# A change to a kernel

A Trainium2 kernel in raw Bass. Each change is traced through the code before it is run; then its result is given, and at the end why.

## The inputs

From the reference program:

~~~python
D_MODEL = 1024
BATCH = 1
SEQ = 1024
DEPTH = 1
DEC_BATCH = 8
DEC_SEQ = 1
PAST_LEN = 1024
PAGE_SIZE = 128
N_ADA = 6
EPS = 1e-6
NEG_INF = -1e30
ROPE_THETA = 500000.0
MLA_HEADS = 8
Q_LORA = 256
KV_LORA = 128
QK_NOPE = 64
QK_ROPE = 32
QK_DIM = QK_NOPE + QK_ROPE
V_HEAD = 64
LAT_DIM = KV_LORA + QK_ROPE
Q_BLOCK = 128
DIL_GROUPS = ((128, 1), (512, 4), (2048, 16))
N_DIL_GROUPS = 3
DIL_HEADS = 4
DIL_HEAD_DIM = 128
ROT_DIM = DIL_HEAD_DIM // 4
PEER_HEADS = 8
N_KEYS = 128
N_EXPERTS = N_KEYS * N_KEYS
PK_DIM = 256
PK_HALF = PK_DIM // 2
PEER_TOPK = 16
PEER_BLOCK = 256
O_KVL = Q_LORA
O_KR = O_KVL + KV_LORA
O_DIL = O_KR + QK_ROPE
O_GATE = O_DIL + 3 * N_DIL_GROUPS * DIL_HEADS * DIL_HEAD_DIM
IN_COLS = O_GATE + 2 * D_MODEL
MLA_OUT = MLA_HEADS * V_HEAD
DIL_OUT = DIL_HEADS * DIL_HEAD_DIM
kernel_name = 'hybrid_mla_dilated_peer_step'
~~~

The reference program's inputs, by name, type and shape:

~~~text
x_prompt: float32 [1, 1024, 1024]
x_sample: float32 [8, 1, 1024]
c_prompt: float32 [1, 1024]
c_sample: float32 [8, 1024]
cache_latent: float32 [1, 80, 128, 160]
state_dil0: float32 [1, 8, 128, 2, 4, 128]
state_dil1: float32 [1, 8, 512, 2, 4, 128]
state_dil2: float32 [1, 8, 1024, 2, 4, 128]
page_table: int32 [8, 8]
norm_mix_g: float32 [1, 1024]
norm_ffn_g: float32 [1, 1024]
w_ada: float32 [1, 1024, 6144]
b_ada: float32 [1, 6144]
w_in: float32 [1, 1024, 7072]
g_q_lora: float32 [1, 256]
g_kv_lora: float32 [1, 128]
w_uq: float32 [1, 256, 8, 96]
w_uk: float32 [1, 128, 8, 64]
w_uv: float32 [1, 128, 8, 64]
g_mla_qn: float32 [1, 96]
g_mla_kn: float32 [1, 96]
g_dil_qn: float32 [1, 128]
g_dil_kn: float32 [1, 128]
w_branch_mla: float32 [1, 512, 1024]
w_branch_dil: float32 [1, 512, 1024]
w_out: float32 [1, 1024, 1024]
w_pq: float32 [1, 1024, 2048]
sub_keys: float32 [1, 8, 2, 128, 128]
expert_u: float32 [1, 16384, 1024]
expert_v: float32 [1, 16384, 1024]
~~~

## The kernel

This version passes the check below. Parts that the changes do not touch are left out, as marked.

~~~python
from contextlib import ExitStack
import concourse.bass as bass
import numpy as np
from concourse import mybir
F32 = mybir.dt.float32
F32R = mybir.dt.float32r
I32 = mybir.dt.int32
U32 = mybir.dt.uint32
ACT = mybir.ActivationFunctionType
ALU = mybir.AluOpType
AX = mybir.AxisListType
P = 128
D = 1024
KD = D // P
# ... lines 15 to 26 left out
LAT = KVL + ROPE
# ... lines 28 to 32 left out
PAGE, NPAGE, PAST = 128, 8, 1024
# ... lines 34 to 40 left out
class Steps:
    def __init__(self, sem):
        self.sem, self.n, self.off = sem, 0, None
    def value(self):
        return self.n if self.off is None else self.off + self.n
    def __call__(self, eng, ins):
        ins.then_inc(self.sem, 1)
        self.n += 1
        eng.wait_ge(self.sem, self.value())
# ... lines 50 to 55 left out
class Turn:
    def __init__(self, by=1):
        self.by, self.n = by, {}
    def take(self, eng, sem, times=1):
        self.n[sem.name] = self.n.get(sem.name, 0) + self.by * times
        eng.wait_ge(sem, self.n[sem.name])
# ... lines 62 to 70 left out
class Core:
    def __init__(self):
        self.stage_sems = []
    def sem(self, name):
        self.stage_sems.append(self.nc.alloc_semaphore(name))
        return self.stage_sems[-1]
# ... lines 77 to 80 left out
def setup(nc, c, ctx, IN, OUT):
    def sem(name):
        return ctx.enter_context(nc.semaphore(name))
    def sb(name, shape, dt=F32):
        return ctx.enter_context(nc.sbuf_tensor(name, shape, dt))
    c.nc, c.IN, c.OUT = nc, IN, OUT
    c.psum = ctx.enter_context(nc.psum_tensor("banks", [P, 8, 512], F32))
    c.ps = [c.psum[:, i] for i in range(8)]
    c.vstep = Steps(sem("vector_step"))
    c.astep = Steps(sem("scalar_step"))
# ... lines 91 to 120 left out
        ins = pe.matmul(bank[:, 0:CH], c.ones[:, :], sq[:, k, :], start=(k == 0), stop=(k == n - 1))
# ... lines 122 to 131 left out
def stage_ada(c):
    nc, IN = c.nc, c.IN
    SL = 4
    with ExitStack() as ctx:
        sb = lambda name, shape: ctx.enter_context(nc.sbuf_tensor(name, shape, F32))
# ... lines 137 to 140 left out
        w_in = [c.sem(f"ada_w_in{j}") for j in range(SL)]
        c_in, small_in, silu, mm = c.sem("ada_c_in"), c.sem("ada_small_in"), c.sem("ada_silu"), c.sem("ada_mm")
        sig_done, ones_done = c.sem("ada_sig"), c.sem("ada_ones")
# ... lines 144 to 146 left out
        with nc.Block() as block:
            @block.sync
            def _(sp):
                sp.dma_start(cT[:], IN["cT"]).then_inc(c_in, 16)
                for j in range(SL):
                    sp.dma_start(w[j][:], IN["w_ada"][j]).then_inc(w_in[j], 16)
                with sp.Fori(1, turns) as i:
                    for j in range(SL):
                        sp.wait_ge(mm, (i - 1) * SL + j + 1)
                        sp.dma_start(w[j][:], IN["w_ada"][bass.ds(i * SL + j, 1)]
                                     .rearrange("o p k n -> (o p) k n")).then_inc(w_in[j], 16)
            @block.scalar
            def _(act):
                for dst, src in ((bT, "b_adaT"), (c.gT, "gainsT"), (c.rows, "row_gains"), (c.ident, "ident"),
                                 (c.rot, "rot"), (c.masks, "masks"), (c.iota, "iota")):
                    act.dma_start(dst[:], IN[src]).then_inc(small_in, 16)
# ... lines 163 to 165 left out
            def _(dve):
# ... lines 167 to 173 left out
                for r, w, scale in ((R_QN, QK, MSCALE), (R_DQ, DE, DSCALE)):
                    dve.tensor_scalar(c.rows[:, r:r + w], c.rows[:, r:r + w], scale, None, ALU.mult)
                gain_scale(dve, c, 0)
            @block.tensor
            def _(pe):
                pe.wait_ge(silu, 1)
                with pe.Fori(0, turns) as i:
                    for j in range(SL):
                        pe.wait_ge(w_in[j], i * 16 + 16)
                        for k in range(KD):
                            ins = pe.matmul(out[:, bass.ds((i * SL + j) * (1 + NSA), 1 + NSA)], w[j][:, k, :],
                                            sc[:, k, :], start=(k == 0), stop=(k == KD - 1))
                        ins.then_inc(mm, 1)
def stage_norm(c, name, src, n, into=None):
    nc = c.nc
    with ExitStack() as ctx:
        sb = lambda t, shape: ctx.enter_context(nc.sbuf_tensor(f"{name}_{t}", shape, F32))
# ... lines 191 to 195 left out
        s = {t: c.sem(f"{name}_{t}") for t in ("sq", "sum", "root", "inv", "xn", "h", "h_sample")}
        x_in = [c.sem(f"{name}_x_in{k}") for k in range(KD)]
        gs, sh = c.gs[:, n], c.mod[:, 3 * n]
        h = into or c.hT
        with nc.Block() as block:
# ... lines 201 to 205 left out
            def _(act):
                for k in range(KD):
                    act.wait_ge(x_in[k], 16)
                    if k >= 2:
                        act.wait_ge(s["sum"], k - 1)
                    act.activation(sq[k % 2][:], x[:, k], ACT.Square).then_inc(s["sq"], 1)
                act.wait_ge(s["sum"], KD)
                for i in range(NCH):
                    act.activation(root[:, i * CH:(i + 1) * CH], c.ps[i][:, 0:CH], ACT.Sqrt,
                                   scale=1.0 / D, bias=c.eps[:]).then_inc(s["root"], 1)
# ... lines 216 to 221 left out
            def _(pe):
                for k in range(KD):
# ... lines 224 to 227 left out
                    ins.then_inc(s["sum"], 1)
# ... lines 229 to 262 left out
    ins = dve.tensor_tensor(out[:, :, RH:2 * RH], t[2], t[3], ALU.add)
# ... lines 264 to 267 left out
def stage_mla_project(c):
    nc, IN, OUT = c.nc, c.IN, c.OUT
    HB = MH // 2
    with ExitStack() as ctx:
        sb = lambda t, shape: ctx.enter_context(nc.sbuf_tensor("mp_" + t, shape, F32))
# ... lines 273 to 292 left out
        s = {t: c.sem("mp_" + t) for t in names}
        lat_out = [s["lat_out"], c.sem("mp_lat_out1")]
        A, B, KV, TR, KN, V, X0, X1 = c.ps
# ... lines 296 to 298 left out
        with nc.Block() as block:
            @block.sync
            def _(sp):
                for m in range(2):
                    sp.dma_start(w_q[:, m], IN["w_q"][m]).then_inc(s["w_in"], 16)
                for dst, src in ((w_kv, "w_kv"), (w_uq, "w_uq"), (w_uk, "w_uk"), (w_uv, "w_uv")):
                    sp.dma_start(dst[:], IN[src]).then_inc(s["w_in"], 16)
# ... lines 306 to 312 left out
            def _(pe):
# ... lines 314 to 327 left out
                def project(t):
# ... lines 329 to 332 left out
                    for half, bank in ((0, A), (1, B)):
                        for k in range(2):
                            ins = pe.matmul(bank[0:n, 0:HB * QK], zq[:, k, t0:t0 + n],
                                            w_uq[:, k, half * HB * QK:(half + 1) * HB * QK],
# ... lines 337 to 342 left out
                def turn_heads(t, x, mm, copied, fin):
                    n = TILES[t][1]
                    pe.wait_ge(fin, t + 1)
                    for half, bank in ((0, X0), (1, X1)):
                        if fin is s["q_fin"]:
                            pe.wait_ge(s["kT_copy"], 2 * t + half + 1)
                        elif t:
                            pe.wait_ge(s["qT_copy"], 2 * t - 1 + half)
                        for h in range(HB):
                            ins = pe.transpose(bank[0:QK, h * P:h * P + n], x[0:n, half * HB + h, :],
# ... lines 353 to 371 left out
            def _(act):
# ... lines 373 to 385 left out
                for t, (t0, n) in enumerate(TILES):
                    if t:
                        act.wait_ge(s["qT_mm"], 2 * t)
                    for half, bank in ((0, A), (1, B)):
                        act.wait_ge(s["q_mm"], 2 * t + half + 1)
                        hs = slice(half * HB, (half + 1) * HB)
                        src = bank[0:n, 0:HB * QK].rearrange("p (h d) -> p h d", d=QK)
                        act.activation(qs[0:n, hs, :], src, ACT.Copy).then_inc(s["q_copy"], 1)
                        if t and half == 0:
# ... lines 395 to 426 left out
                    for half, bank in ((0, X0), (1, X1)):
                        act.wait_ge(s["kT_mm"], 2 * t + half + 1)
                        dst = c.KT[:, :, t0:t0 + n] if n == P else c.KTs
                        act.activation(dst[:, half * HB:(half + 1) * HB, :],
# ... lines 431 to 433 left out
            def _(dve):
# ... lines 435 to 445 left out
                for t, (t0, n) in enumerate(TILES):
# ... lines 447 to 452 left out
                    dve.scalar_tensor_tensor(out=L[0:n, 0:KVL], in0=L[0:n, 0:KVL], scalar=one[0:n, 2:3],
                                             in1=c.rows[0:n, R_KVL:R_KVL + KVL], op0=ALU.mult,
                                             op1=ALU.mult).then_inc(s["lat"], 1)
                    c.vstep(dve, dve.tensor_tensor(krr[0:n, 0], L[0:n, KVL:LAT],
                                                   c.rows[0:n, R_KN + NOPE:R_KN + QK], ALU.mult))
                    rotate(dve, c, krr[0:n], krr[0:n], c.rot[:, 0, t], tmp)
                    normed_rows(dve, c, qs[0:n], ss_q[0:n], root_q[0:n], inv_q[0:n],
                                c.rows[:, R_QN:R_QN + QK], QK, s["q_root"], tn, None)
# ... lines 461 to 466 left out
                    normed_rows(dve, c, kn, ss_k[0:n], root_k[0:n], inv_k[0:n],
                                c.rows[:, R_KN:R_KN + NOPE], NOPE, s["k_root"], tn, None)
# ... lines 469 to 471 left out
                    for half, bank in ((0, X0), (1, X1)):
                        dve.wait_ge(s["qT_mm"], 2 * t + half + 1)
                        dst = c.QT[:, :, t0:t0 + n] if n == P else c.QTs
                        dve.tensor_copy(dst[:, half * HB:(half + 1) * HB, :],
# ... lines 476 to 479 left out
def stage_attention(c, name, heads, width, QT, KT, V, span, finish, normed):
# ... lines 481 to 483 left out
    U = len(units)
# ... lines 485 to 489 left out
    ends = [max(i for i, g in enumerate(turns) if g[0] == u) + 1 for u in range(U)]
    kd = QT.shape[0]
    with ExitStack() as ctx:
        sb = lambda t, shape: ctx.enter_context(nc.sbuf_tensor(f"{name}_{t}", shape, F32))
# ... lines 494 to 497 left out
        s = {t: c.sem(f"{name}_{t}") for t in "mm nmax exp turn copy pv out tile".split()}
        S = [c.ps[0:2], c.ps[2:4]]
# ... lines 500 to 511 left out
        def values(pe, u):
            b, h = units[u]
            k0, nb, _, _ = span(b)
            pe.wait_ge(s["copy"], ends[u])
# ... lines 516 to 521 left out
        with nc.Block() as block:
# ... lines 523 to 547 left out
            def _(act):
                def exps(u):
# ... lines 550 to 552 left out
                    if u >= 2:
                        act.wait_ge(s["turn"], ends[u - 2])
# ... lines 555 to 582 left out
            def _(dve):
                def maxima(u):
# ... lines 585 to 590 left out
                    at = (m0 % 4) * P
                    w = mask.shape[1]
                    c.vstep(dve, dve.tensor_tensor(bank[:, at:at + w], bank[:, at:at + w], mask, ALU.add))
# ... lines 594 to 633 left out
class TurnOutput:
    per_tile = 1
    def __init__(self, c, dst):
        self.c, self.dst = c, dst
        self.used, self.copied = c.sem("mo_turned"), c.sem("mo_copied")
# ... lines 639 to 657 left out
def stage_mla_sample(c):
    nc, IN = c.nc, c.IN
# ... lines 660 to 663 left out
    with ExitStack() as ctx:
        sb = lambda t, shape, dt=F32: ctx.enter_context(nc.sbuf_tensor("ms_" + t, shape, dt))
        table = sb("page_table", [1, NSA * NPAGE], I32)
        rows = sb("rows", [P, NSA * NPAGE, LAT])
# ... lines 668 to 689 left out
        s = {t: c.sem("ms_" + t) for t in ("w_in table prep qw kr tr trc kn sq red sc root inv invt invc new nmax "
                                           "exp norm pt ptc ctx ctxc out zero").split()}
        pages_in = [c.sem(f"ms_pages{b}") for b in range(NSA)]
        S = c.ps[6:8]
        with nc.Block() as block:
            @block.sync
            def _(sp):
                sp.dma_start(table[:], IN["page_table"]).then_inc(s["table"], 16)
                sp.wait_ge(s["table"], 16)
                for b in range(NSA):
                    with sp.Fori(b * NPAGE, (b + 1) * NPAGE) as i:
                        page = sp.value_load(table[0:1, bass.ds(i, 1)], min_val=0, max_val=IN["cache"].shape[0] - 1)
                        sp.dma_start(rows[:, bass.ds(i, 1), :].rearrange("p o d -> p (o d)"),
                                     IN["cache"][bass.ds(page, 1)].rearrange("o p d -> (o p) d"))\
                          .then_inc(pages_in[b], 16)
            @block.tensor
            def _(pe):
# ... lines 707 to 712 left out
                def turn(q):
                    b, half = divmod(q, 2)
                    if half == 0:
# ... lines 716 to 719 left out
                    for j in range(HALF):
                        pe.transpose(c.ps[q % 2][:, j * P:(j + 1) * P], rows[:, q * HALF + j, 0:KVL], c.ident[:, :])
                    for j in range(HALF):
                        ins = pe.transpose(c.ps[2 + q % 2][0:ROPE, j * P:(j + 1) * P],
                                           krr[b % 2][:, half * HALF + j, :], c.ident[:, :])
                    ins.then_inc(s["tr"], 1)
                turn(0)
                for q in range(NQ):
                    b, half = divmod(q, 2)
# ... lines 729 to 738 left out
                    pe.matmul(S[half][0:R, :], qwz[:, b * R:(b + 1) * R], cT[q % 2][:, :],
                              start=(b == 0), stop=False)
                    pe.matmul(S[half][0:R, :], qrz[:, b * R:(b + 1) * R], krT[q % 2][:, :],
# ... lines 742 to 757 left out
                for b in range(NSA):
                    for j in range(NPAGE):
                        last = b == NSA - 1 and j == NPAGE - 1
                        ins = pe.matmul(c.ps[3][:, b:R:NSA], rows[:, b * NPAGE + j, 0:KVL], pT[:, j, b:R:NSA],
# ... lines 762 to 770 left out
            def _(act):
                for dst, src in ((w_ukT, "w_ukT"), (w_uk, "w_uk"), (w_uv, "w_uv"), (diag, "diag")):
                    act.dma_start(dst[:], IN[src]).then_inc(s["w_in"], 16)
# ... lines 774 to 801 left out
            def _(dve):
# ... lines 803 to 814 left out
                def rope_keys(b):
# ... lines 816 to 819 left out
                    kr = rows[:, pg, KVL:LAT]
                    gain = c.rows[:, R_KN + NOPE:R_KN + QK].unsqueeze(1).to_broadcast([P, NPAGE, ROPE])
# ... lines 822 to 863 left out
def stage_dilated_project(c, g, w, wh, wl, sb):
    nc, IN, OUT = c.nc, c.IN, c.OUT
    NB = len(TILES)
    if True:
# ... lines 868 to 871 left out
        s = {t: c.sem(f"dp{g}_{t}") for t in
             "h_hi h_lo w_hi w_lo mm zcopy zsq ss root fin tr trc vcopy k_out v_out".split()}
        w_in = [c.sem(f"dp{g}_w{i}") for i in range(3)]
        k_out = [c.sem(f"dp{g}_k_out{i}") for i in range(3)]
# ... lines 876 to 885 left out
        def stored(v):
            return 16 * sum(len(z_stores(x)) for x in range(v % 3, v + 1, 3))
# ... lines 888 to 903 left out
        with nc.Block() as block:
            @block.gpsimd
            def _(pool):
                for ch in range(1 if g else 0, 3):
                    if ch == 2:
                        pool.wait_ge(s["mm"], NB)
                    pool.dma_start(w[ch % 2][:], IN["w_dil"][ch * NG + g]).then_inc(w_in[ch], 16)
            @block.sync
            def _(sp):
                for v in range(n_norm):
# ... lines 914 to 916 left out
                    for rows, dst in lots:
                        sp.dma_start(dst, z[v % 3][rows].rearrange("p h d -> p (h d)")).then_inc(k_out[v % 3], 16)
                count = 0
                for b in range(NB):
# ... lines 921 to 923 left out
                    for rows, dst in lots:
                        src = c.dV[rows, b, :] if b < NB - 1 else c.dvs[:, g, :]
# ... lines 926 to 997 left out
            def _(dve):
                tn = Turn()
                low_parts(dve, 0)
                for v in range(n_norm):
# ... lines 1002 to 1005 left out
                    gain = c.rows[:, R_DQ:R_DQ + DE] if ch == 0 else c.rows[:, R_DK:R_DK + DE]
# ... lines 1007 to 1017 left out
class StoreOutput:
    def __init__(self, c, g, w):
        self.c, self.g = c, g
        self.used = c.sem(f"da{g}_stored")
# ... lines 1022 to 1025 left out
        self.w_in = [c.sem(f"da{g}_w_in{j}") for j in range(4)]
        self.ada_mm, self.next_in = c.sem(f"da{g}_ada_mm"), c.sem(f"da{g}_next_in")
# ... lines 1028 to 1046 left out
    def gpsimd(self, pool):
        for m in range(2 * KD if self.ada else 0):
            if m == 4:
                pool.dma_start(self.w[0][:], self.c.IN["w_dil"][self.g + 1]).then_inc(self.next_in, 16)
            if m >= 4:
                pool.wait_ge(self.ada_mm, m - 3)
            pool.dma_start(self.slots[m % 4], self.c.IN["w_ada"][self.ada * KD + m]).then_inc(self.w_in[m % 4], 16)
# ... lines 1054 to 1060 left out
def stage_dilated_combine(c):
    nc = c.nc
    W = GW + 2 * DH
    with ExitStack() as ctx:
        sb = lambda t, shape: ctx.enter_context(nc.sbuf_tensor("dc_" + t, shape, F32))
# ... lines 1066 to 1070 left out
        x_in = [c.sem(f"dc_x_in{i}") for i in range(2)]
        s = {t: c.sem("dc_" + t) for t in "diff exp y turn copy".split()}
# ... lines 1073 to 1130 left out
def stage_dilated_sample(c):
    nc, IN = c.nc, c.IN
    R = DH * NSA
    KROWS = [128, 128, 64]
    with ExitStack() as ctx:
        sb = lambda t, shape, dt=F32: ctx.enter_context(nc.sbuf_tensor("ds_" + t, shape, dt))
        kv = [sb(f"kv{i}", [P, 2, 2 * GW]) for i in range(3)]
        V = [sb(f"v{g}", [P, NSA, GW]) for g in range(NG)]
# ... lines 1139 to 1146 left out
        s = {t: c.sem("ds_" + t) for t in "diag zero kT t new fill nmax exp norm pt ptc out qz vv".split()}
        kv_in = [c.sem(f"ds_kv_in{i}") for i in range(3)]
        pairs = [(g, b) for g in range(NG) for b in range(0, NSA, 2)]
        with nc.Block() as block:
            @block.sync
            def _(sp):
                sp.dma_start(diag[:], IN["diag"][0:R]).then_inc(s["diag"], 16)
                for i, (g, b) in enumerate(pairs):
# ... lines 1155 to 1158 left out
                    src = IN[f"state{g}"][b:b + 2, 0:step * (n - 1) + 1:step, :].rearrange("b p f -> p b f")
# ... lines 1160 to 1236 left out
def stage_mix(c):
    nc, IN = c.nc, c.IN
    KO = GW // P
    with ExitStack() as ctx:
        sb = lambda t, shape, dt=F32: ctx.enter_context(nc.sbuf_tensor("mx_" + t, shape, dt))
# ... lines 1242 to 1251 left out
        s = {n: c.sem("mx_" + n) for n in "w_hi w_lo mm sig y y_hi y_lo out_mm out stored".split()}
        w_in = [c.sem(f"mx_w_in{i}") for i in range(2)]
        x_in = [c.sem(f"mx_x_in{m}") for m in range(KD)]
# ... lines 1255 to 1267 left out
        with nc.Block() as block:
            @block.sync
            def _(sp):
                for m in range(KD):
                    if m >= 2:
                        sp.wait_ge(s["mm"], NCH * (m - 1))
                    for dst, src in ((wb[m % 2][:, 0:KO], IN["w_mla"][m]), (wb[m % 2][:, KO:], IN["w_dilb"][m]),
                                     (w[m % 2][:, 0:KD], IN["w_gate"][m]), (w[m % 2][:, KD:], IN["w_gate"][KD + m])):
                        sp.dma_start(dst, src).then_inc(w_in[m % 2], 16)
                for m in range(KD):
# ... lines 1278 to 1281 left out
                    sp.dma_start(w[m % 2][:, 0:KD], IN["w_out"][m]).then_inc(w_in[m % 2], 16)
                    if m == 1:
                        for k in range(KD):
                            sp.dma_start(x[:, k], IN["xT"][:, k]).then_inc(x_in[k], 16)
# ... lines 1286 to 1290 left out
            def _(pe):
                for u, (m, i) in enumerate(units):
# ... lines 1293 to 1298 left out
                    for n, (src, at) in enumerate(((c.o_mlaT, 0), (c.o_dilT, KO))):
                        for k in range(KO):
                            pe.matmul(bank[2 + n][:, 0:CH], wb[m % 2][:, at + k, :], src[:, k, cols],
# ... lines 1302 to 1372 left out
class Picks:
    def __init__(self, c, ctx):
        sb = lambda t, shape, dt=F32: ctx.enter_context(c.nc.sbuf_tensor("pk_" + t, shape, dt))
# ... lines 1376 to 1389 left out
        self.diff, self.exp, self.done = (c.sem("pk_" + t) for t in ("diff", "exp", "done"))
    def best_pairs(self, dve, t, half):
        c, n = self.c, TILES[t][1]
        HH = PH // 2
        hs = slice(half * HH, (half + 1) * HH)
# ... lines 1395 to 1408 left out
        c.vstep(dve, ins)
        for h in range(HH):
            ins = dve.max_index(besti[0:n, h, 8:16], best[0:n, h, 8:16], rest[0:n, h])
        c.vstep(dve, ins)
    def indices(self, dve, t, half):
        c, n = self.c, TILES[t][1]
        HH = PH // 2
        hs = slice(half * HH, (half + 1) * HH)
        four = [n, HH, TOPK, TOPK]
        besti = self.besti[0:n, hs]
        dve.tensor_scalar(self.part[0:n, 0], besti, 4, None, ALU.logical_shift_right)
        dve.tensor_scalar(self.part[0:n, 1], besti, 15, None, ALU.bitwise_and)
        c.vstep(dve, dve.tensor_copy(self.topf[0:n], c.topi[0:n, t, hs]))
        c.vstep(dve, dve.tensor_copy(self.partf[0:n], self.part[0:n]))
        for j in range(2):
            c.vstep(dve, dve.tensor_tensor(
                self.eq[0:n], self.partf[0:n, j].unsqueeze(3).to_broadcast(four),
                c.iota[0:n, 0:TOPK].unsqueeze(1).unsqueeze(1).to_broadcast(four), ALU.is_equal))
            c.vstep(dve, dve.tensor_tensor(
                self.eq[0:n], self.eq[0:n], self.topf[0:n, :, j].unsqueeze(2).to_broadcast(four), ALU.mult))
            c.vstep(dve, dve.tensor_reduce(self.axes[0:n, j, hs], self.eq[0:n], AX.X, ALU.add))
    def differences(self, dve, t):
        c, n = self.c, TILES[t][1]
        best = self.best
        c.vstep(dve, dve.tensor_copy(self.st[0:n, 0], best[0:n, :, 0]))
        dve.tensor_tensor(best[0:n], best[0:n], self.st[0:n, 0].unsqueeze(2).to_broadcast([n, PH, TOPK]),
                          ALU.subtract).then_inc(self.diff, 1)
    def exps(self, act, t):
        n = TILES[t][1]
        act.wait_ge(self.diff, t + 1)
        act.activation(self.best[0:n], self.best[0:n], ACT.Exp).then_inc(self.exp, 1)
    def finish(self, dve, t):
        c, n = self.c, TILES[t][1]
        dve.wait_ge(self.exp, t + 1)
        c.vstep(dve, dve.tensor_reduce(self.st[0:n, 0], self.best[0:n], AX.X, ALU.add))
        c.vstep(dve, dve.reciprocal(self.st[0:n, 1], self.st[0:n, 0]))
        c.vstep(dve, dve.tensor_tensor(self.gate[t % 2][0:n].rearrange("p (h k) -> p h k", k=TOPK), self.best[0:n],
                                       self.st[0:n, 1].unsqueeze(2).to_broadcast([n, PH, TOPK]), ALU.mult))
        a = self.axes[0:n].rearrange("p j h k -> p j (h k)")
        dve.scalar_tensor_tensor(out=self.expert[t % 2][0:n], in0=a[:, 0], scalar=float(NK), in1=a[:, 1],
                                 op0=ALU.mult, op1=ALU.add).then_inc(self.done, 1)
        dve.wait_ge(self.done, t + 1)
def stage_ffn(c):
    nc, IN, OUT = c.nc, c.IN, c.OUT
    HP = 2 * PH
    NT = len(TILES)
    LAST = NT - 1
    EARLY = 3
# ... lines 1457 to 1464 stand in the diff
    batches = [(t, b) for t in range(NT) for b in range(TAILB if t == LAST else PER)]
    first = [batches.index((t, 0)) for t in range(NT)] + [len(batches)]
    UNITS = KD * HP
    with ExitStack() as ctx:
        sb = lambda t, shape, dt=F32: ctx.enter_context(nc.sbuf_tensor("ff_" + t, shape, dt))
        pk = Picks(c, ctx)
        w = [sb(f"w{i}", [P, KD, P]) for i in range(2)]
        keys = sb("keysT", [P, HP, NK])
# ... lines 1473 to 1479 stand in the diff
        act_of = sb("gelu", [P, RB, G])
        a = sb("a", [P, RB, G])
        diag = sb("diag", [P, DB, G, P])
        out = sb("out", [P, D])
        x1 = sb("x1", [P, KD, P])
        ts = sb("tail_y", [P, KD, NSA])
        owner = sb("owner", [NSA, P])
        ownerT = sb("ownerT", [P, NSA])
# ... lines 1488 to 1500 stand in the diff
            T = lambda t, a: c.top[0:TILES[t][1], t, hp // 2, hp % 2, a:a + 8]
            I = lambda t, a: c.topi[0:TILES[t][1], t, hp // 2, hp % 2, a:a + 8]
            for i, t in enumerate(tiles):
                n = TILES[t][1]
                if part == 0:
                    ins = dve.max(T(t, 0), sc[0:n, i])
                elif part == 1:
                    dve.max_index(I(t, 0), T(t, 0), sc[0:n, i])
                    ins = dve.match_replace(sc2[0:n, i], T(t, 0), sc[0:n, i], NEG)
                elif part == 2:
                    ins = dve.max(T(t, 8), sc2[0:n, i])
                else:
                    ins = dve.max_index(I(t, 8), T(t, 8), sc2[0:n, i])
            ins.then_inc(s["top"], 1)
        with nc.Block() as block:
            @block.sync
            def _(sp):
                sp.dma_start(keys[:], IN["keysT"]).then_inc(s["keys_in"], 16)
                for n in range(2 * HP):
                    if n >= 2:
                        sp.wait_ge(s["q_mm"], n - 1)
                    sp.dma_start(w[n % 2][:], IN["w_pq"][n % HP]).then_inc(w_in[n % 2], 16)
                    if n == HP:
                        sp.dma_start(x1[:], c.dram["x1_dram"][:, :, 0:P]).then_inc(s["x_in"], 16)
                sp.dma_start(owner[:], IN["owner"]).then_inc(s["small_in"], 16)
                sp.dma_start(ownerT[:], IN["ownerT"]).then_inc(s["small_in"], 16)
                for t, (t0, n) in enumerate(TILES):
                    if t == LAST:
                        sp.wait_ge(pk.done, NT)
                        sp.dma_start(c.dram["tail_pick"], pk.expert[t % 2][0:NSA]).then_inc(s["tail_out"], 16)
                        sp.dma_start(c.dram["tail_gate"], pk.gate[t % 2][0:NSA]).then_inc(s["tail_out"], 16)
                        sp.wait_ge(s["tail_out"], 32)
                        for dst, src in ((pick_t, "tail_pick"), (gate_t, "tail_gate")):
                            sp.dma_start(dst[:], c.dram[src].rearrange("t (s g) -> (t s) g", g=TAILB * G))\
                              .then_inc(s["tail_in"], 16)
                    if t:
                        q0, m = TILES[t - 1]
                        sp.wait_ge(s["y"], t)
                        sp.dma_start(OUT["yT"][:, :, q0:q0 + m], x1[:, :, 0:m]).then_inc(s["stored"], 16)
                        sp.wait_ge(s["stored"], 16 * t)
                        sp.dma_start(x1[:, :, 0:n], c.dram["x1_dram"][:, :, t0:t0 + n]).then_inc(s["x_in"], 16)
                sp.wait_ge(s["y"], NT)
                sp.dma_start(OUT["yT"][:, :, NPR:TOK], x1[:, :, 0:NSA]).then_inc(s["stored"], 16)
                sp.wait_ge(s["stored"], 16 * NT)
            @block.gpsimd
            def _(pool):
                for B, (t, b) in enumerate(batches):
                    if b == 0 and t < LAST:
                        pool.wait_ge(pk.done, t + 1)
# ... lines 1550 to 1563 stand in the diff
                    dve.wait_ge(s["sc_copy"], hp + 1)
                    for part in range(4):
                        top16(dve, part, range(EARLY), hp)
                        dve.wait_ge(s["top"], hp * 4 + part + 1)
                for half in range(2):
                    pk.best_pairs(dve, 0, half)
                    pk.indices(dve, 0, half)
                pk.differences(dve, 0)
                pk.finish(dve, 0)
                def add_out(t):
                    n = TILES[t][1]
                    dve.wait_ge(s["turn"], t + 1)
                    dve.wait_ge(s["x_in"], 16 * (t + 1))
                    src = T.rearrange("p a (m q) -> p (a m) q", q=P)[:, :, 0:n]
                    if t == LAST:
                        c.vstep(dve, dve.tensor_tensor(ts[:], src, gate2[:, :, 1:], ALU.mult))
                        ins = dve.tensor_tensor(x1[:, :, 0:n], x1[:, :, 0:n], ts[:], ALU.add)
                    else:
                        for f in range(KD):
                            ins = dve.scalar_tensor_tensor(out=x1[:, f, :], in0=src[:, f], scalar=gate2[:, f, 0:1],
                                                           in1=x1[:, f, :], op0=ALU.mult, op1=ALU.add)
                    ins.then_inc(s["y"], 1)
                for B, (t, b) in enumerate(batches):
                    if b == 0:
# ... lines 1588 to 1595 stand in the diff
                    if 0 <= hp < HP and 2 <= part < 6:
                        if part == 2:
                            dve.wait_ge(s["sc_copy"], HP + hp + 1)
                        else:
                            dve.wait_ge(s["top"], (HP + hp) * 4 + part - 2)
                        top16(dve, part - 2, LATE, hp)
                    if t < LAST:
                        if b in (20, 28):
                            pk.best_pairs(dve, t + 1, (b - 20) // 8)
                        if b in (24, 32):
                            pk.indices(dve, t + 1, (b - 24) // 8)
                        if b == 34:
                            pk.differences(dve, t + 1)
                        if b == 40:
                            pk.finish(dve, t + 1)
                        if b == 12 and t:
                            add_out(t - 1)
                add_out(LAST - 1)
                add_out(LAST)
            @block.scalar
            def _(act):
                def queries(n, width, chunks):
                    if n >= 2:
                        act.wait_ge(s["sc_mm"], n - 1)
                    act.wait_ge(s["q_mm"], n + 1)
                    for i in range(chunks):
                        ins = act.activation(qT[n % 2][:, i * width:(i + 1) * width], Q[:, i, 0:width], ACT.Copy)
                    ins.then_inc(s["q_copy"], 1)
                def scores(n, tiles):
                    if n:
                        act.wait_ge(s["top"], 4 * n)
                    act.wait_ge(s["sc_mm"], n + 1)
                    full = len([t for t in tiles if TILES[t][1] == P])
                    for i in range(0, full, 4):
                        m = min(4, full - i)
                        ins = act.activation(sc[:, i:i + m],
                                             S[:, i // 4, 0:m * NK].rearrange("p (t k) -> p t k", k=NK), ACT.Copy)
                    if full < len(tiles):
                        ins = act.activation(sc[0:NSA, full], S[0:NSA, 1, NK:2 * NK], ACT.Copy)
                    ins.then_inc(s["sc_copy"], 1)
                def h_copy(t):
                    act.wait_ge(s["h_mm"], t + 1)
                    ins = act.activation(h_row[t % 2][:].rearrange("p (a q) -> p a q", a=2), T, ACT.Copy)
                    ins.then_inc(s["h_copy"], 1)
                def weights(B):
                    t, b = batches[B]
                    g = gate_t if t == LAST else pk.gate[t % 2]
                    base = ownerT if t == LAST else c.ident
                    width = NSA if t == LAST else P
                    act.wait_ge(s["dot"], B + 1)
                    act.activation(act_of[:, B % RB], dots[:, B % RB], ACT.Gelu).then_inc(s["gelu"], 1)
                    if t == LAST and b == 0:
                        act.wait_ge(s["small_in"], 32)
                    act.wait_ge(s["gelu"], B + 1)
                    for j in range(G):
                        ins = act.activation(a[:, B % RB, j:j + 1], act_of[:, B % RB, j:j + 1], ACT.Copy,
                                             scale=g[:, b * G + j:b * G + j + 1])
                    ins.then_inc(s["a"], 1)
                    act.wait_ge(s["a"], B + 1)
                    if B >= DB:
                        act.wait_ge(s["sum"], B - DB + 1)
                    for j in range(G):
                        ins = act.activation(diag[:, B % DB, j, 0:width], base[:, 0:width], ACT.Copy,
                                             scale=a[:, B % RB, j:j + 1])
# ... lines 1660 to 1668 left out
                for B, (t, b) in enumerate(batches):
                    weights(B)
# ... lines 1671 to 1677 left out
                    if b == 0 and t:
                        act.wait_ge(s["sum"], first[t])
# ... lines 1680 to 1688 left out
                act.wait_ge(s["sum"], len(batches))
# ... lines 1690 to 1692 left out
            def _(pe):
# ... lines 1694 to 1703 left out
                def h_rows(t):
# ... lines 1705 to 1709 left out
                    if t == LAST:
                        pe.wait_ge(s["htc"], 1)
                        for half in range(2):
                            ins = pe.matmul(T[:, half], owner[:], h_tail[:, half * 512:(half + 1) * 512],
                                            start=True, stop=True)
                    else:
                        for m in range(KD):
                            ins = pe.transpose(T[:, m // 4, (m % 4) * P:(m % 4 + 1) * P], c.h2[:, m, t0:t0 + P],
                                               c.ident[:, :])
                    ins.then_inc(s["h_mm"], 1)
                def turn_out(t):
                    n = TILES[t][1]
                    pe.wait_ge(s["out"], t + 1)
                    pe.wait_ge(s["h_copy"], min(t + 2, NT))
                    if t:
                        pe.wait_ge(s["y"], t)
                    for m in range(KD):
                        ins = pe.transpose(T[:, m // 4, (m % 4) * P:(m % 4) * P + n], out[0:n, m * P:(m + 1) * P],
                                           c.ident[0:n, 0:n])
                    ins.then_inc(s["turn"], 1)
                def queries(n):
                    pe.wait_ge(w_in[n % 2], 16 * (n // 2 + 1))
                    if n:
                        pe.wait_ge(s["q_copy"], n)
                    for k in range(KD):
                        ins = pe.matmul(Q[:, 0, 0:NE], w[n % 2][:, k, :], c.h2[:, k, 0:NE], start=(k == 0),
                                        stop=(k == KD - 1))
                    ins.then_inc(s["q_mm"], 1)
                def late_queries(n, k):
                    if k == 0:
                        pe.wait_ge(w_in[n % 2], 16 * (n // 2 + 1))
                        pe.wait_ge(s["q_copy"], n)
                    for i in range(2):
                        ins = pe.matmul(Q[:, i, 0:CL], w[n % 2][:, k, :], c.h2[:, k, NE + i * CL:NE + (i + 1) * CL],
                                        start=(k == 0), stop=(k == KD - 1))
                    if k == KD - 1:
                        ins.then_inc(s["q_mm"], 1)
                pe.wait_ge(s["keys_in"], 16)
                queries(0)
                for hp in range(HP):
                    if hp + 1 < HP:
                        queries(hp + 1)
                    scores(hp, range(EARLY))
                h_rows(0)
                h_rows(1)
                for B, (t, b) in enumerate(batches):
                    n = TILES[t][1]
                    hp, k = divmod(unit(t, b), KD)
                    if hp < HP:
                        late_queries(HP + hp, k)
                    if k == 0 and 1 <= hp <= HP:
                        scores(HP + hp - 1, LATE)
                    pe.wait_ge(s["diag"], B + 1)
# ... lines 1763 to 1773 stand in the diff
                    if b == 20 and t == LAST - 1:
                        pe.wait_ge(s["y"], t)
                        pe.wait_ge(s["small_in"], 32)
                        for m in range(KD):
                            ins = pe.transpose(T[0:NSA, m // 4, (m % 4) * P:(m % 4 + 1) * P], c.h2[:, m, NPR:TOK],
                                               c.ident[:, :])
                        ins.then_inc(s["ht"], 1)
                    if b == 26 and 1 <= t < LAST:
                        h_rows(t + 1)
                turn_out(LAST - 1)
                turn_out(LAST)
def build_program(nc, IN, OUT, upto=99, dbg=None):
    with ExitStack() as ctx:
        c = Core()
        setup(nc, c, ctx, IN, OUT)
        late = ctx.enter_context(ExitStack())
        c.ident, c.ones, c.iota = right_side(c, late, dict(ident=[P, P], ones=[P, P], iota=[P, NK]))
        with ExitStack() as outs, ExitStack() as early:
            c.silu_c, c.b_adaT, c.rows, c.rot, c.masks, c.QTs, c.KTs, c.lat_s = right_side(c, early, dict(
                silu_c=[P, KD, 1 + NSA], b_adaT=[P, ADA * KD], rows=[P, ROWG], rot=[P, NG + 1, len(TILES), 2 * RH], masks=[P, 3, P],
                QTs=[QK, MH, NSA], KTs=[QK, MH, NSA], lat_s=[NSA, LAT]))
            c.hT_life = early.enter_context(ExitStack())
            c.hT, = right_side(c, c.hT_life, dict(hT=[P, KD, TOK]))
            c.o_mlaT = outs.enter_context(nc.sbuf_tensor("o_mlaT", [P, MH * VH // P, TOK], F32))
            stage_ada(c)
            stage_norm(c, "norm1", IN["xT"], 0)
            with ExitStack() as mla:
                c.QT = mla.enter_context(nc.sbuf_tensor("QT", [QK, MH, NPR], F32))
                c.KT = mla.enter_context(nc.sbuf_tensor("KT", [QK, MH, NPR], F32))
                c.Vm = mla.enter_context(nc.sbuf_tensor("Vm", [P, NPR // P, MH * VH], F32))
                stage_mla_project(c)
                c.end_stage()
                stage_attention(c, "ma", MH, VH, c.QT, c.KT, c.Vm, lambda b: (0, b + 1, b, c.masks[:, 1, :]),
                                TurnOutput(c, c.o_mlaT), True)
                c.end_stage()
            stage_mla_sample(c)
            c.end_stage()
            c.hh, c.x_mix = same_place(c, outs, [P, KD, TOK], [("h1_high", F32R), ("mx_x", F32)])
            c.hT_life.close()
            c.hl, c.y_high = same_place(c, c.hT_life, [P, KD, TOK], [("h1_low", F32R), ("mx_y_high", F32R)], side="right")
            dsb = lambda t, shape: outs.enter_context(nc.sbuf_tensor("d_" + t, shape, F32))
            c.dqs, c.dks = (dsb(t, [P, NG, DH, NSA]) for t in ("qs", "ks"))
            c.dvs = dsb("vs", [NSA, NG, GW])
            with ExitStack() as work:
                wsb = lambda t, shape, dt=F32: work.enter_context(nc.sbuf_tensor("d_" + t, shape, dt))
                c.dQ, c.dK = (wsb(t, [P, DH, NPR]) for t in ("Q", "K"))
                c.dV = wsb("V", [P, NPR // P, GW])
                w, wl = zip(*(same_place(c, work, [P, KD, GW], [(f"d_w{i}", F32), (f"d_w_low{i}", F32R)])
# ... lines 1822 to 1845 left out
            return
        stage_ffn(c)
def dump(nc, c, dbg):
    s = c.sem("dbg")
    with nc.Block() as block:
        @block.sync
        def _(sp):
            for i, (dst, src) in enumerate(dbg(c)):
                sp.dma_start(dst, src).then_inc(s, 16)
                sp.wait_ge(s, 16 * i + 16)
def feature_tiles(a, inner):
    r, n = a.shape
    return np.ascontiguousarray(a.reshape(r // P, P, n // inner, inner).transpose(2, 1, 0, 3))
def angles(pos, half):
    inv = (np.float32(THETA) ** (-np.arange(half, dtype=np.float32) / np.float32(half))).astype(np.float32)
    ang = pos.astype(np.float32)[:, None] * inv[None]
    return np.cos(ang), np.sin(ang)
OUTS = dict(yT=(P, KD, TOK), latent_prompt=(NPR, LAT), latent_sample=(NSA, LAT))
for _g, (_w, _) in enumerate(GROUPS):
    OUTS[f"dil{_g}_prompt"] = (min(_w, NPR), 2, GW)
    OUTS[f"dil{_g}_sample"] = (NSA, 2, GW)
def lay_out(x):
    a = {k: np.asarray(v) for k, v in x.items()}
    w = {k: a[k][0] for k in a if a[k].shape[:1] == (1,) and k not in ("x_prompt", "c_prompt")}
    col = lambda v: v.reshape(-1, P).T
    fm = lambda t: np.ascontiguousarray(t.T.reshape(KD, P, -1).transpose(1, 0, 2))
    out = {}
    out["xT"] = fm(np.concatenate([a["x_prompt"][0], a["x_sample"][:, 0]]))
    out["cT"] = fm(np.concatenate([a["c_prompt"], a["c_sample"]]))
    out["w_ada"] = feature_tiles(w["w_ada"], P)
    out["b_adaT"] = np.ascontiguousarray(col(w["b_ada"]))
    kn = np.zeros((P, 1), np.float32)
    kn[0:NOPE, 0] = w["g_mla_kn"][0:NOPE]
    out["gainsT"] = np.concatenate([col(w["norm_mix_g"]), col(w["norm_ffn_g"]), col(w["g_q_lora"]), kn], 1)
    rg = np.concatenate([w["g_kv_lora"], w["g_mla_qn"], w["g_mla_kn"], w["g_dil_qn"], w["g_dil_kn"]])
    out["row_gains"] = np.ascontiguousarray(np.broadcast_to(rg, (P, ROWG)))
    out["ident"] = np.eye(P, dtype=np.float32)
    w_in = w["w_in"]
    out["w_q"] = feature_tiles(w_in[:, 0:QL], P)
    out["w_kv"] = feature_tiles(w_in[:, QL:O_DIL], LAT)[0]
    out["w_dil"] = feature_tiles(w_in[:, O_DIL:O_GATE], GW)
    out["w_gate"] = feature_tiles(w_in[:, O_GATE:], P)
    out["w_uq"] = feature_tiles(w["w_uq"].reshape(QL, MH * QK), MH * QK)[0]
    out["w_uk"] = np.ascontiguousarray(w["w_uk"].reshape(KVL, MH * NOPE))
    out["w_uv"] = np.ascontiguousarray(w["w_uv"].reshape(KVL, MH * VH))
    out["w_ukT"] = np.ascontiguousarray(w["w_uk"].transpose(2, 1, 0))
    out["w_mla"] = feature_tiles(w["w_branch_mla"], P)
    out["w_dilb"] = feature_tiles(w["w_branch_dil"], P)
# ... lines 1894 to 1900 stand in the diff
    out["page_table"] = a["page_table"].reshape(1, -1)
    for g in range(NG):
        out[f"state{g}"] = w[f"state_dil{g}"].reshape(NSA, -1, 2 * GW)
    pos = np.arange(NPR)
    orders = [pos] + [np.concatenate([pos[sub_slice(g, b)] for b in range(NPR // P)]) for g in range(NG)]
    rot = np.zeros((P, 4, len(TILES), 2 * RH), np.float32)
    for n, o in enumerate(orders):
        cs = np.concatenate(angles(o, RH), 1).reshape(-1, P, 2 * RH)
        rot[:, n, 0:8] = cs.transpose(1, 0, 2)
        rot[:, n, 8] = np.concatenate(angles(np.array([PAST]), RH), 1)
    out["rot"] = rot
    q, k = np.arange(P)[:, None], np.arange(P)[None]
    causal = np.where(k <= q, 0, NEG)
    prev = np.where(k >= q, 0, NEG)
    pair = np.where((k <= q) & (k % 2 == q % 2), 0, NEG)
    out["iota"] = np.broadcast_to(np.arange(NK, dtype=np.float32), (P, NK))
    hb = np.arange(MH * NSA)[:, None]
    out["diag"] = np.where(hb % NSA == np.arange(NSA)[None], 0, NEG).astype(np.float32)
    out["masks"] = np.stack([prev, causal, pair], 1).astype(np.float32)
    return {k: np.ascontiguousarray(v) for k, v in out.items()}
def kernel(**inputs):
    from concourse import bacc
    from concourse.bass_utils import run_bass_kernel_spmd
    nc = bacc.Bacc("TRN2", target_bir_lowering=False, num_devices=1)
    arrays = lay_out(inputs)
    IN = {k: nc.dram_tensor("in_" + k, v.shape, mybir.dt.from_np(v.dtype), kind="ExternalInput").ap()
          for k, v in arrays.items()}
    OUT = {k: nc.dram_tensor("out_" + k, shape, F32, kind="ExternalOutput").ap() for k, shape in OUTS.items()}
    build_program(nc, IN, OUT)
    res = run_bass_kernel_spmd(nc, [{"in_" + k: v for k, v in arrays.items()}], core_ids=[0]).results[0]
    r = {k: res["out_" + k] for k in OUTS}
    y = r["yT"].transpose(2, 1, 0).reshape(TOK, D)
    dil = [r[f"dil{g}_prompt"].reshape(1, 1, -1, 2, DH, DE) for g in range(NG)]
    dil += [r[f"dil{g}_sample"].reshape(1, NSA, 1, 2, DH, DE) for g in range(NG)]
    return (y[0:NPR].reshape(1, NPR, D), y[NPR:].reshape(NSA, 1, D), r["latent_prompt"].reshape(1, 1, NPR, LAT),
            r["latent_sample"].reshape(1, NSA, 1, LAT), *dil)
~~~

## The check

Each version is built for the chip and then run in the instruction-level simulator with its race detector on. The run must end, and the outputs must be finite and agree with the reference within bounds. A version can fail by a data race, a semaphore race, a deadlock, NaN or inf, wrong values, a read of memory that it has not written, or a refusal by the build. The simulator fills memory that was never written with NaN and refuses most reads of bytes that still belong to an earlier tile. The race detector takes semaphore waits and drains, with what follows from them, as order. Queue order serves between TensorE's matmuls and transposes, except in the row-tile case below; on another engine it does not order a compute instruction's write after an earlier compute instruction's read, whatever the distance. It also counts as data races, when nothing orders them, two engines on one PSUM bank and 32-partition quadrant, reads included; two matmuls from different row tiles of one tiling mode into one bank and quadrant; and two Pool instructions in which different Q7 cores both read or both write the same 16 partitions, the cores being counted from each operand's start partition. A wait on an engine's compute instruction covers its earlier compute instructions. Most reads of SBUF or PSUM bytes last written under another tensor's name are refused, padding included.

## Change 1, to the kernel above

~~~diff
--- before.py
+++ after.py
@@ -1457,8 +1457,8 @@
     NE = EARLY * P
     CL = (TOK - NE) // 2
     LATE = list(range(EARLY, NT))
-    G, RB = 2, 5
-    RS = G * RB
+    G, RB, VB = 2, 4, 6
+    RS, VS = G * RB, G * VB
     DB = 3
     PER = PH * TOPK // G
     TAILB = PH * TOPK * NSA // P // G
@@ -1473,7 +1473,8 @@
         qT = [sb(f"qT{i}", [P, 2 * CL]) for i in range(2)]
         sc = sb("sc", [P, len(LATE), NK])
         sc2 = sb("sc_rest", [P, len(LATE), NK])
-        rows = [sb(f"rows{i}", [P, 2 * D]) for i in range(RS)]
+        rows = [sb(f"u_rows{i}", [P, D]) for i in range(RS)]
+        v_rows = [sb(f"v_rows{i}", [P, D]) for i in range(VS)]
         h_row = [sb(f"h_row{i}", [P, D]) for i in range(2)]
         h_tail = c.h2[0:NSA, 0, 0:D]
         dots = sb("dots", [P, RB, G])
@@ -1488,13 +1489,14 @@
         pick_t = sb("pick_tail", [P, TAILB * G], U32)
         gate_t = sb("gate_tail", [P, TAILB * G])
         rows_in = [c.sem(f"ff_rows_in{i}") for i in range(RS)]
+        v_in = [c.sem(f"ff_v_in{i}") for i in range(VS)]
         w_in = [c.sem(f"ff_w_in{i}") for i in range(2)]
         s = {n: c.sem("ff_" + n) for n in ("keys_in q_mm q_copy sc_mm sc_copy top small_in x_in stored tail_out tail_in "
                                            "ht htc h_mm h_copy dot gelu a diag sum out turn y").split()}
         Q, S, A, T = c.psum[:, 0:2], c.psum[:, 2:4], c.psum[:, 4:6], c.psum[:, 6:8]
         gate2 = c.mod[:, 5]
-        def uses(b, r):
-            return (b * G + r) // RS + 1
+        def uses(b, r, ring):
+            return (b * G + r) // ring + 1
         def unit(t, b):
             return t * PER + b
         def top16(dve, part, tiles, hp):
@@ -1550,14 +1552,22 @@
                     elif b == 0:
                         pool.wait_ge(s["tail_in"], 32)
                     if B >= RB:
-                        pool.wait_ge(s["sum"], B - RB + 1)
+                        pool.wait_ge(s["gelu"], B - RB + 1)
                     picks = pick_t if t == LAST else pk.expert[t % 2]
                     for j in range(G):
                         r = B % RB * G + j
                         at = picks[:, b * G + j:b * G + j + 1]
-                        pool.indirect_dma_start(out=rows[r][:, :], out_offset=None, in_=IN["uv"][:, :],
+                        pool.indirect_dma_start(out=rows[r][:, :], out_offset=None, in_=IN["u"][:, :],
                                                 in_offset=bass.IndirectOffsetOnAxis(ap=at, axis=0))\
                             .then_inc(rows_in[r], 16)
+                    if B >= VB:
+                        pool.wait_ge(s["sum"], B - VB + 1)
+                    for j in range(G):
+                        r = B % VB * G + j
+                        at = picks[:, b * G + j:b * G + j + 1]
+                        pool.indirect_dma_start(out=v_rows[r][:, :], out_offset=None, in_=IN["v"][:, :],
+                                                in_offset=bass.IndirectOffsetOnAxis(ap=at, axis=0))\
+                            .then_inc(v_in[r], 16)
             @block.vector
             def _(dve):
                 for hp in range(HP):
@@ -1588,8 +1598,8 @@
                         dve.wait_ge(s["h_copy"], t + 1)
                     for j in range(G):
                         r = B % RB * G + j
-                        dve.wait_ge(rows_in[r], 16 * uses(B, j))
-                        ins = dve.tensor_tensor_reduce(rows[r][:, 0:D], rows[r][:, 0:D], h_row[t % 2][:], 1.0, 0.0,
+                        dve.wait_ge(rows_in[r], 16 * uses(B, j, RS))
+                        ins = dve.tensor_tensor_reduce(rows[r][:], rows[r][:], h_row[t % 2][:], 1.0, 0.0,
                                                        ALU.mult, ALU.add, dots[:, B % RB, j:j + 1])
                     ins.then_inc(s["dot"], 1)
                     hp, part = divmod(unit(t, b) - KD, KD)
@@ -1763,11 +1773,12 @@
                     if b == 0 and t:
                         pe.wait_ge(s["out"], t)
                     for j in range(G):
-                        r = B % RB * G + j
+                        r = B % VB * G + j
+                        pe.wait_ge(v_in[r], 16 * uses(B, j, VS))
                         ends = dict(start=(b == 0 and j == 0), stop=(B + 1 == first[t + 1] and j == G - 1))
                         for half in range(2):
                             ins = pe.matmul(A[0:n, half, :], diag[:, B % DB, j, 0:n],
-                                            rows[r][:, D + half * 512:D + (half + 1) * 512], **ends)
+                                            v_rows[r][:, half * 512:(half + 1) * 512], **ends)
                     ins.then_inc(s["sum"], 1)
                     if b == 4 and 1 <= t < LAST:
                         turn_out(t - 1)
@@ -1894,7 +1905,7 @@
     out["w_out"] = feature_tiles(w["w_out"], P)
     out["w_pq"] = feature_tiles(w["w_pq"], P)
     out["keysT"] = np.ascontiguousarray(w["sub_keys"].transpose(3, 0, 1, 2).reshape(P, 2 * PH, NK))
-    out["uv"] = np.concatenate([w["expert_u"], w["expert_v"]], 1)
+    out["u"], out["v"] = w["expert_u"], w["expert_v"]
     at = np.arange(P) // (P // NSA) == np.arange(NSA)[:, None]
     out["owner"], out["ownerT"] = at.astype(np.float32), at.T.astype(np.float32)
     out["cache"] = w["cache_latent"]
~~~

### Trace

1. Hunks in order.
 - Constants: `RB` goes from 5 to 4, `VB = 6` is new, `RS` = 8 and `VS` = 12. `RB` also sizes `dots`, `act_of` ("gelu") and `a`.
 - Buffers: ten `[P, 2*D]` rows become eight `u_rows` and twelve `v_rows`, all `[P, D]`.
 - Semaphores: `v_in` (12) is new, and `rows_in` shrinks to 8. `uses` takes a ring length.
 - Pool: the u gather waits on `gelu` instead of `sum`. A second gather into `v_rows` waits on `sum` with `VB`.
 - Vector: the whole of `rows[r]` is reduced against `h_row`.
 - PE: it waits on `v_in[r]` and reads `v_rows`.
 - Host: `uv` is split into `u` and `v`.

2. Space. Before, 10 × 8192 = 81920 bytes per partition. After, 8 × 4096 + 12 × 4096 = 32768 + 49152 = 81920. `dots`, `act_of` and `a` each lose 8 bytes. The stage does not grow.

3. Host arrays. `DEPTH = 1`, and `w` strips the leading axis as it did for the old concatenate, which joined the two on axis 1. Each array is therefore [16384, 1024]. `IN["u"][:, :]` is a whole tensor with offset axis 0, and one row of 1024 fp32 fills `rows[r][:, :]`. The `v` inside the comprehension `for k, v in out.items()` is only a loop variable, not a key clash. Each name is an ExternalInput filled before the run.

4. Slot arithmetic. For u, `r = B % RB * G + j` equals (2B+j) mod 8, and the count is (2B+j)//8+1. B=0 gives slots 0 and 1 with wait 16; B=3 gives 6 and 7 with 16; B=4 gives 0 and 1 with 32. For v, r = (2B+j) mod 12: B=5 gives 10 and 11 with 16, and B=6 gives 0 and 1 with 32. There are 8×64+4 = 516 batches. For B=515, j=1, u is slot 7 with 129×16 = 2064, and v is slot 11 with 86×16 = 1376. Slots and counts agree at each place.

5. Is a u slot refilled while Vector still uses it? At B=4, Pool waits `gelu` ≥ 1. ACT's Gelu of batch 0 follows `act.wait_ge(s["dot"], B + 1)`, and `dot` sits on the second reduce, which covers the first. In-place writes and reads of slots 0 and 1 are complete. At B=100, `gelu` ≥ 97 means batch 96, the former owner, is done. No PE read of u rows remains, because the matmul operand is now `v_rows`.

6. Is a v slot refilled under PE? At B=6, Pool waits `sum` ≥ 1, posted on the last matmul of batch 0. At B=515, `sum` ≥ 510 covers batch 509, which held slots 10 and 11. The chain closes at `pool.wait_ge(s["sum"], B - VB + 1)`. Each slot's earlier DMA had fully posted, since PE waited on `v_in`, so two DMAs never share a semaphore in flight. For `rows_in`, Vector waited on the earlier count before `dot`, and `gelu` carries that to Pool. The gather shares its semaphore only with its own predecessors, and the GpSimd queue's 16 increments are awaited in full, as the Trainium skill's DMA page requires.

7. Does the smaller `RB` break the small rings?
 - `dots[:, B % 4]`: Vector at B overwrites what Gelu of B-4 read. Vector waited on `rows_in`, whose DMA followed `gelu` ≥ B-3. This is ordered.
 - `act_of`: Gelu at B overwrites what the scale copies of B-4 read on the same engine. Queue order is not enough, but ACT ran `act.wait_ge(s["a"], B + 1)` in batch B-4, covering those copies.
 - `a`: the copies at B overwrite what the diag copies of B-4 read. In batch B-1, ACT waited `sum` ≥ (B-1)-3+1 = B-3, so batch B-4 is summed, and PE had waited on its `diag` before that. At B=4, the wait in batch 3 is `sum` ≥ 1, so batch 0 is complete. The margin is exactly zero, yet it holds; 3 slots would not have.

8. The wait removed from before the u gather also gave Vector knowledge of PE and of finished gathers. Who needed it? `pk.finish(dve, t + 1)` at b=40 writes `expert[(t+1)%2]` and `gate[(t+1)%2]`, last used by tile t-1. The new v gathers also read `expert`, and Vector never waits on `v_in`. Take t=1, B=104: Vector has waited on u of B=104. Pool issued that after the v wait of B=103, `sum` ≥ 98, so batches 0 to 97 are summed and their v gathers landed. Tile 0 ends at batch 63. For `gate`, u of 104 followed `gelu` ≥ 101, which covers ACT's earlier scale copies of tile 0. Both rewrites are ordered.

9. `h_row` is rewritten by ACT in `h_copy`. PE prepares tile t+1 at b=26 of tile t, and the row being replaced served tile t-1, whose dots ACT has already awaited in `weights` if the copy follows that point. The call sites lie in the left-out ACT lines, but this dependence does not pass through Pool.

10. Can the Pool order cause a deadlock? u(B) needs `gelu` of B-4 and, through v(B-1), `sum` of B-7.
 - PE at B-7 needs `diag` and v(B-7), both of which precede u(B) in Pool order.
 - At b=12 of tile t, Vector waits for `turn` t, which PE issues at b=4, when dots and v of 64t+4 suffice.
 - Late scores: Vector waits at unit 8hp+10 for PE's scores at unit 8hp+8. Those need no later u row.
 - ACT's printed wait `sum` ≥ `first[t]` comes after `weights` of the tile's first batch and needs only batches before it.
 - The old condition was `sum` of B-5, so the new `gelu` of B-4 additionally needs ACT's tail of batch B-5. The printed parts of that tail depend on `top` units at least 3 batches back. The left-out calls cannot be checked fully.
 
 No cycle appears.

11. Tail. For LAST, Pool waits `tail_in` ≥ 32 before both gathers read `pick_t`. `TAILB*G` = 8 columns. `gate_t` reaches ACT through u, `dot` and `dot`'s wait. PE reads `diag[:, slot, j, 0:8]` (128×8) against 128×512 of `v_rows`, into one 2 KiB bank per half. It has waited on `v_in`, so no unwritten byte is read.

12. Operands. The reduce has SBUF inputs `rows[r]` and `h_row`, both starting at partition 0, and the matmul stays fp32 with 512 columns. Accumulation flags are unchanged, so A keeps one open group per bank. Semaphores rise by 10 in this stage; the total depends on the left-out `end_stage`, though the stage itself uses under 50.

13. Weighing. No certain fault emerged. The riskiest new access is the v gather's read of `expert`, which Vector later overwrites; it closes through `pool.wait_ge(s["sum"], B - VB + 1)` ahead of the next u gather. The tightest ring is `a`, closed by `act.wait_ge(s["sum"], B - DB + 1)`. Remaining doubt lies in the left-out ACT tail and the semaphore total. The forecast is a pass.

Verdict before the run: it passes the check (chance of passing: 88 in 100).

### Result

The version passed the check. It also gave the right result on a Trainium2 chip.

## Why change 1 passed

A near version failed with a data race:

~~~text
RaceCondition: Single-core race (core 0)
WRITE(ff_dots) without proper synchronization with prior op READ(ff_dots) which is Activation instruction #1196, but this WRITE is only synchronized with Activation instructions through #1195.
Prior Instruction I-26987 : ACT Activation wait:S[ff_dot]>=1 out=[dt.float32@ff_gelu_set:[[8, 128], [1, 2]]] in=[dt.float32@ff_dots_set:[[8, 128], [1, 2]], 0, 1, 0] func=ActivationFunctionType.Gelu  update:S[ff_gelu]++1
[cut]
~~~

From that version to this one:

~~~diff
--- before.py
+++ after.py
@@ -1553,5 +1553,5 @@
                         pool.wait_ge(s["tail_in"], 32)
                     if B >= RB:
-                        pool.wait_ge(s["dot"], B - RB + 1)
+                        pool.wait_ge(s["gelu"], B - RB + 1)
                     picks = pick_t if t == LAST else pk.expert[t % 2]
                     for j in range(G):
~~~

Change 1 replaces Pool's wait on PE before the u gather with a wait on ScalarE. That wait protects more than the row slots. `dots[:, B % RB]` is written by Vector's `tensor_tensor_reduce` and read by `Gelu`. With `RB` = 4, batch 4 writes the columns that batch 0's Gelu reads, and Vector waits on no ACT semaphore per batch.

The order is indirect. Pool runs `pool.wait_ge(s["gelu"], B - RB + 1)`, which is `gelu` ≥ 1 at B=4, then issues the gather. Vector waits for that gather in `dve.wait_ge(rows_in[r], 16 * uses(B, j, RS))`. So Gelu 0 is complete before the new write to `dots`.

The near version waited on `s["dot"]`, which Vector itself posts. That frees the u rows but says nothing of Gelu. Its message names exactly this: a WRITE to `ff_dots` not ordered after Activation #1196, the Gelu with `wait:S[ff_dot]>=1`, so batch 0. The writer is not named; likely batch 4's reduce.

The earlier kernel waited on `s["sum"]`, which follows `diag`, `a` and `gelu`, so Gelu was covered there too. The deciding rule, that semaphore waits and what follows from them give order, comes from the stated check.

The trace in hindsight. The forecast was right. Step 7 decided it: its `dots` item names the pair and the closing wait.

Step 7 is false on `a`: "The margin is exactly zero, yet it holds; 3 slots would not have." Before the scale copies of batch B, ACT runs `act.wait_ge(s["gelu"], B + 1)`; a wait on a compute instruction covers its engine's earlier compute instructions, so the diag copies through batch B-1 are done. Three slots would also be ordered there (not run). Step 13 repeats this with "The tightest ring is `a`".

Steps 9 and 10 rest partly on left-out ACT lines; "at least 3 batches back" in step 10 is a guess. The pass settles the deadlock and semaphore-total doubts, and the chip result was right.

To carry over. When a change swaps the semaphore that frees a gather slot, list every smaller ring whose reuse was ordered only through that gather, and check that the new semaphore covers the ring's last reader, not just the slot's.
